# A change to a kernel

A Trainium2 kernel in raw Bass. Each change is traced through the code before it is run; then its result is given, and at the end why.

## The inputs

From the reference program:

~~~python
D_MODEL = 1024
BATCH = 1
SEQ = 256
DEPTH = 2
N_META = 16
EPS = 1e-6
MASK_VALUE = -1e30
SWA_HEADS = 8
SWA_KV_HEADS = 2
SWA_HEAD_DIM = 64
SWA_WINDOW = 128
SWA_BLOCK = 128
MLA_HEADS = 8
MLA_Q_LORA = 384
MLA_KV_LORA = 256
MLA_NOPE_DIM = 64
MLA_ROPE_DIM = 32
MLA_V_DIM = 64
MLA_QUERY_BLOCK = 128
ROPE_THETA = 10000.0
ATTN_ALIGN = 128
ATTN_SPLITS = (SWA_HEADS * SWA_HEAD_DIM, SWA_KV_HEADS * SWA_HEAD_DIM, SWA_KV_HEADS * SWA_HEAD_DIM,
               MLA_Q_LORA, MLA_KV_LORA, MLA_ROPE_DIM)
ATTN_IN = sum(ATTN_SPLITS)
ATTN_MIX = SWA_HEADS * SWA_HEAD_DIM + MLA_HEADS * MLA_V_DIM
GLA_HEADS = 4
GLA_KEY_DIM = D_MODEL // 2
GLA_VALUE_DIM = D_MODEL
GLA_HEAD_K = GLA_KEY_DIM // GLA_HEADS
GLA_HEAD_V = GLA_VALUE_DIM // GLA_HEADS
GLA_GATE_RANK = 16
GLA_GATE_TAU = 16.0
GLA_CHUNK = 64
GLA_SPLITS = (GLA_KEY_DIM, GLA_KEY_DIM, GLA_VALUE_DIM, GLA_VALUE_DIM, GLA_GATE_RANK)
GLA_IN = sum(GLA_SPLITS)
PEER_N_KEYS = 128
PEER_EXPERTS = PEER_N_KEYS ** 2
def setup_inputs(seed: int = 0) -> dict:
    key = jax.random.key(seed)
    ks = jax.random.split(key, 22)
    def nrm(i, shape, scale):
        return jax.random.normal(ks[i], shape, jnp.float32) * scale
    NA, NG = N_ATTN_LAYERS, N_GLA_LAYERS
    return {
        "x": nrm(0, (BATCH, SEQ, D_MODEL), 1.0),
        "meta_tokens": nrm(1, (N_META, D_MODEL), 1.0),
        "attn_norm": 1.0 + nrm(2, (NA, D_MODEL), 0.02),
        "attn_w_in": nrm(3, (NA, D_MODEL, ATTN_IN), D_MODEL ** -0.5),
        "mla_q_norm": 1.0 + nrm(4, (NA, MLA_Q_LORA), 0.02),
        "mla_w_uq": nrm(5, (NA, MLA_Q_LORA, MLA_HEADS * (MLA_NOPE_DIM + MLA_ROPE_DIM)), MLA_Q_LORA ** -0.5),
        "mla_kv_norm": 1.0 + nrm(6, (NA, MLA_KV_LORA), 0.02),
        "mla_w_ukv": nrm(7, (NA, MLA_KV_LORA, MLA_HEADS * (MLA_NOPE_DIM + MLA_V_DIM)), MLA_KV_LORA ** -0.5),
        "swa_sinks": nrm(8, (NA, SWA_HEADS), 0.5),
        "attn_w_out": nrm(9, (NA, ATTN_MIX, D_MODEL), ATTN_MIX ** -0.5),
        "gla_norm": 1.0 + nrm(10, (NG, D_MODEL), 0.02),
        "gla_w_in": nrm(11, (NG, D_MODEL, GLA_IN), D_MODEL ** -0.5),
        "gla_w_gate": nrm(12, (NG, GLA_GATE_RANK, GLA_KEY_DIM), GLA_GATE_RANK ** -0.5),
        "gla_b_gate": nrm(13, (NG, GLA_KEY_DIM), 0.1),
        "gla_out_norm": 1.0 + nrm(14, (NG, GLA_HEAD_V), 0.02),
        "gla_w_out": nrm(15, (NG, GLA_VALUE_DIM, D_MODEL), GLA_VALUE_DIM ** -0.5),
        "ffn_norm": 1.0 + nrm(16, (DEPTH, D_MODEL), 0.02),
        "peer_w_query": nrm(17, (DEPTH, D_MODEL, PEER_HEADS * PEER_KEY_DIM), D_MODEL ** -0.5),
        "peer_sub_keys": nrm(18, (DEPTH, 2, PEER_N_KEYS, PEER_KEY_DIM // 2), (PEER_KEY_DIM // 2) ** -0.5),
        "peer_u": nrm(19, (DEPTH, PEER_EXPERTS, D_MODEL), D_MODEL ** -0.5),
        "peer_v": nrm(20, (DEPTH, PEER_EXPERTS, D_MODEL), (PEER_HEADS * PEER_TOPK) ** -0.5),
        "final_norm": 1.0 + nrm(21, (D_MODEL,), 0.02),
    }
def setup_inputs(seed=0):
    import zlib
    import numpy as np
    out = dict(_drawn_inputs(seed))
    spreads = {}
    factors = {'attn_norm': 5.688,
     'mla_q_norm': 8.0,
     'mla_kv_norm': 8.0,
     'swa_sinks': 64.0,
     'gla_norm': 2.686,
     'gla_out_norm': 19.144,
     'ffn_norm': 31.117,
     'final_norm': 7.555}
    for name, (base, spread) in spreads.items():
        noise = np.random.default_rng([zlib.crc32(name.encode()), seed]).standard_normal(out[name].shape)
        drawn = base * np.exp(spread * noise) if base else spread * noise
        out[name] = __import__('jax').numpy.asarray(drawn.astype(out[name].dtype))
    for name, factor in factors.items():
        out[name] = (out[name] * factor).astype(out[name].dtype)
    return out
~~~

## The kernel

This version passes the check below. Parts that the changes do not touch are left out, as marked.

~~~python
import numpy as np
import concourse.bass as bass
from concourse import mybir
from contextlib import ExitStack
F32 = mybir.dt.float32
U32 = mybir.dt.uint32
ALU = mybir.AluOpType
ACT = mybir.ActivationFunctionType
AX = mybir.AxisListType.X
P = 128
D = 1024
KC = D // P
N_META, SEQ = 16, 256
NB = 3
ROWS = NB * P
PAD = ROWS - N_META - SEQ
LIVE = ROWS - PAD
EPS = 1e-6
NEG = -1e30
HEADS = 16
HALF = HEADS // 2
HD = 64
QD = 96
ROPE = 16
Q_LORA, KV_LORA = 384, 256
WINDOW = 128
GH, GK, GV = 4, 128, 256
GKD, GVD, RANK = GH * GK, GH * GV, 16
TAU = 16.0
CHUNK = 64
TOPK, N_KEYS, PH = 16, 128, 8
EXPERTS = N_KEYS * N_KEYS
U_RING, V_RING = 7, 10
WSLOTS = 2
GATHERED = [(0, 0, 0)] + [(layer, b, x) for layer in range(2) for b in (1, 2) for x in range(PH)]
TILES = len(GATHERED)
SHARE = (1, 5, 9)
LEAD = 4
ADD_BEHIND = LEAD + 2
GAIN_PART = 32
HEAD_GROUPS = ((0,), (1, 2, 3), (4, 5, 6, 7))
CONST_PARTS = [("ident", P), ("pick", P), ("place", P), ("iota", TOPK), ("tri", P), ("after", P),
               ("chunks", 2), ("neghalf", 8), ("cos", NB * ROPE), ("sin", NB * ROPE), ("mask_swa", 432), ("mask_mla", 432)]
CONST_AT = {}
_at = 0
for _n, _w in CONST_PARTS:
    CONST_AT[_n] = (_at, _w)
    _at += _w
CONST_COLS = _at
LIVE_CONSTS = CONST_AT["cos"][0]
SCORE_AT = {2: (0, 272), 0: (272, 16), 1: (288, 144)}
SCORES = 432
LIVE_AT = (0, N_META, N_META + P)
def constants():
    c = np.zeros((P, CONST_COLS), np.float32)
    def put(name, a):
        at, w = CONST_AT[name]
        c[:, at:at + w] = a.reshape(P, w)
    i = np.arange(P)
    put("ident", np.eye(P, dtype=np.float32))
    put("pick", (PAD + i[None] // PH == i[:, None]).astype(np.float32))
    put("place", (PAD + i[:, None] // PH == i[None]).astype(np.float32))
    put("iota", np.broadcast_to(np.arange(TOPK, dtype=np.float32), (P, TOPK)))
    same = i[:, None] // CHUNK == i[None] // CHUNK
    put("tri", (same & (i[:, None] <= i[None])).astype(np.float32))
    put("after", (same & (i[:, None] > i[None])).astype(np.float32))
    put("chunks", (i[:, None] // CHUNK == np.arange(2)[None]).astype(np.float32))
    put("neghalf", np.full((P, 8), -0.5, np.float32))
    inv = np.float32(10000.0) ** (-np.arange(0, 2 * ROPE, 2, dtype=np.float32) / np.float32(2 * ROPE))
    pos = np.stack([i + at for at in LIVE_AT], axis=1).astype(np.float32)
    ang = (pos[:, :, None] * inv[None, None]).astype(np.float32)
    put("cos", np.cos(ang))
    put("sin", np.sin(ang))
    for name, window in (("mask_swa", WINDOW), ("mask_mla", ROWS)):
        m = np.zeros((P, SCORES), np.float32)
        for b, (at, w) in SCORE_AT.items():
            q, k = (LIVE_AT[b] + i)[:, None], np.arange(w)[None]
            m[:, at:at + w] = np.where(((k <= q) & (q - k < window)) | ((b == 0) & (i[:, None] >= N_META)), 0.0, NEG)
        put(name, m)
    return c
class Steps:
    def __init__(self, eng, sem):
        self.eng, self.sem, self.n = eng, sem, 0
    def did(self, ins):
        ins.then_inc(self.sem, 1)
        self.n += 1
    def settle(self):
        self.eng.wait_ge(self.sem, self.n)
    def chain(self, ins):
        self.did(ins)
        self.settle()
def gain_units(n):
    return [("gain", n, i) for i in range(2)]
def query_group(x):
    return next(n for n, heads in enumerate(HEAD_GROUPS) if x in heads)
def early_gla_units(b):
    return [("tr_gla", b, i) for i in range(2)] + [("g1T", b), ("la", b), ("after", b)]
def gla_units(full, rest):
    return (
        [("tr_gla", full, i) for i in range(2)] + [("g1T", full), ("gk", full)] + [("gk", b) for b in rest]
        + [("la", full), ("gq", full), ("gv", full, 0), ("after", full), ("cum", full), ("decay", full), ("tr_qd", full), ("tr_kd", full)]
        + [("gv", b, 0) for b in rest] + [("att", full), ("gv", full, 1)] + [("gv", b, 1) for b in rest] + [("gr", full, 0)]
        + [("st", b, i) for b in rest for i in range(2)] + [("u0", full, i) for i in range(2)]
        + [("o", full, i) for i in range(2)] + [("gr", full, 1)] + [("u1", full, i) for i in range(2)]
        + gain_units(3 if full == 1 else 5) + [("tr_go", full, i) for i in range(2)] + [("go", full, i) for i in range(2)]
        + [("tr_ffn1", full, i) for i in range(2)] + [("pq1", full, n) for n in range(len(HEAD_GROUPS))]
        + gain_units(4 if full == 1 else 6))
def gla_weights(full, rest):
    last = rest[-1] if rest else full
    return [(("gk", full), ("gk", last)), (("gq", full), ("gq", full)), (("gv0", full), ("gv", last, 0)),
            (("gv1", full), ("gv", last, 1)), (("gr0", full), ("gr", full, 0)), (("gr1", full), ("gr", full, 1)),
            (("gla_out0", full), ("go", full, 0)), (("gla_out1", full), ("go", full, 1)),
            (("wq1_0", full), ("pq1", full, 1)), (("wq1_1", full), ("pq1", full, 2))]
META_UNITS = [("tr_meta", 0), ("tr_meta", 1), ("pq_rows", 0), ("pq_rows", 1), ("pq_T",)]
def query_units(b):
    return [("tr_ffn0", b, i) for i in range(2)] + (gain_units(2) if b == 2 else []) + [("pq0", b, n) for n in range(len(HEAD_GROUPS))]
UNITS = (
    gain_units(0) + [("tr_attn", b, i) for b in range(NB) for i in range(2)] + [(n, b) for n in ("mid", "low", "qa") for b in range(NB)]
    + [(n, b, i) for n in ("tr_low", "uq", "ukv") for b in range(NB) for i in range(2)] + [("sk", 0), ("sk", 1)]
    + [("tr_o", 0, 0), ("tr_o", 0, 1), ("ao", 0, 0), ("ao", 0, 1)] + gain_units(1) + [("tr_o", b, i) for b in (1, 2) for i in range(2)]
    + META_UNITS + [("ao", 1, 0), ("ao", 1, 1)] + query_units(1)
    + [("ao", 2, 0), ("ao", 2, 1)] + query_units(2)
    + early_gla_units(0) + gla_units(1, [0]) + gla_units(2, []))
UNIT_AT = {u: n for n, u in enumerate(UNITS)}
assert len(UNIT_AT) == len(UNITS)
WEIGHTS = [("in_mid", ("mid", 2)), ("in_low", ("low", 2)), ("in_qa", ("qa", 2)), ("uq", ("uq", 2, 1)), ("ukv", ("ukv", 2, 1)),
           ("attn_out0", ("ao", 2, 0)), ("attn_out1", ("ao", 2, 1))]
WEIGHTS += gla_weights(1, [0]) + gla_weights(2, [])
GROUP_AT = {g: n for n, (g, _) in enumerate(WEIGHTS)}
UNIT_BANKS = (5, 6, 7)
def build(nc, io):
    ctx = ExitStack()
    with ctx:
        def sb(name, shape, dt=F32):
            return ctx.enter_context(nc.sbuf_tensor(name, shape, dt))
        def sem(name):
            return ctx.enter_context(nc.semaphore(name))
        h = sb("h", [P, NB, D])
        hn = sb("hn", [P, NB, D])
        hT = sb("hT", [P, KC, ROWS])
        gain = sb("gain", [P, D])
        qT = sb("qT", [P, 2, PH, P])
        skT = sb("skT", [P, 2, 2 * N_KEYS])
        con = sb("con", [P, LIVE_CONSTS])
        wring = sb("wring", [P, WSLOTS, KC * 512])
        arena = sb("arena", [P, (U_RING + V_RING) * D + TOPK * P])
        gws = sb("gws", [P, 10128])
        small = sb("small", [P, 64])
        g1w = sb("g1w", [P, KC, RANK])
        rows512 = sb("rows512", [48, 512])
        wgate, gain_rows = rows512[0:32, :], rows512[GAIN_PART:48, :]
        onorm = sb("onorm", [P, GV])
        def part(t, at, *shape):
            n = int(np.prod(shape))
            ap = t[:, at:at + n]
            if len(shape) == 1:
                return ap
            names = "abcd"[:len(shape)]
            return ap.rearrange(f"p ({' '.join(names)}) -> p {' '.join(names)}", **dict(zip(names, shape)))
        def const(name):
            at, w = CONST_AT[name]
            return con[:, at:at + w]
        ident = const("ident")
        bank = ctx.enter_context(nc.psum_tensor("bank", [P, 8 * 512], F32))
        def bk(n, a=0, b=512):
            return bank[:, n * 512 + a:n * 512 + b]
        at = 0
        def take(*shape):
            nonlocal at
            ap = part(arena, at, *shape)
            at += int(np.prod(shape))
            return ap
        v_all = take(NB, HEADS, HD)
        low = take(NB, Q_LORA + KV_LORA + 2 * ROPE)
        acon = take(CONST_COLS - LIVE_CONSTS)
        q_stage = take(2, NB, QD)
        k_stage = take(2, NB, QD)
        qT_head = take(2, LIVE)
        kT_head = take(2, LIVE)
        prob = take(2, SCORES)
        probT = take(2, NB * P)
        sink = take(HEADS)
        low_gain = take(Q_LORA + KV_LORA)
        stat = take(2, 16)
        rt = take(4 * NB * HALF * ROPE)
        assert at <= (U_RING + V_RING) * D + TOPK * P, at
        wq0 = part(gws, 0, 2, KC, 512)
        q_rows = part(gws, 2 * KC * 512, D)
        q_meta = part(gws, 2 * KC * 512 + D, P)
        q_all = part(gws, 0, NB, HEADS, QD)
        k_all = part(gws, NB * HEADS * QD, NB, HEADS, QD)
        q_swa, q_mla = q_all[:, :, 0:HALF, 0:HD], q_all[:, :, HALF:HEADS, :]
        k_mla = k_all[:, :, HALF:HEADS, :]
        masks = acon[:, 2 * NB * ROPE:]
        def acst(name):
            a, w = CONST_AT[name]
            return acon[:, a - LIVE_CONSTS:a - LIVE_CONSTS + w]
        urow = part(arena, 0, U_RING, D)
        vrow = part(arena, U_RING * D, V_RING, D)
        wdiag = part(arena, (U_RING + V_RING) * D, TOPK, P)
        top = sb("top", [P, 2, TOPK])
        top_i = sb("top_i", [P, 2, TOPK], U32)
        top_f = sb("top_f", [P, 2, TOPK])
        pairs = sb("pairs", [P, 2 * TOPK * TOPK])
        cand = pairs[:, 0:256]
        cand_rest = pairs[:, 256:512]
        onehot = part(pairs, 0, 2 * TOPK, TOPK)
        rest = part(pairs, 256, 2, N_KEYS)
        best = sb("best", [P, TOPK])
        best_j = sb("best_j", [P, TOPK], U32)
        digit = sb("digit", [P, 2, TOPK], U32)
        digit_f = sb("digit_f", [P, 2, TOPK])
        picked = sb("picked", [P, 2, TOPK])
        idx = sb("idx", [P, 4, TOPK], U32)
        dots = sb("dots", [P, 2, TOPK])
        gl = sb("gl", [P, TOPK])
        gate_e = sb("gate_e", [P, 2, TOPK])
        z = sb("z", [P, 2, 4])
        wgt = sb("wgt", [P, 2, TOPK])
        xnow = bank[:, 0:1024]
        score = bk(2, 0, 256)
        yacc = bank[:, 1536:2560]
        gat = 0
        def gtake(*shape):
            nonlocal gat
            ap = part(gws, gat, *shape)
            gat += int(np.prod(shape))
            return ap
        gq = gtake(GKD)
        gk = gtake(2, GKD)
        gv = gtake(2, GVD)
        gr = gtake(GVD)
        la = gtake(2, GKD)
        ex = gtake(2, GKD)
        qdT = gtake(GKD)
        kdT = gtake(GKD)
        state0 = gtake(GH, GV)
        state1 = gtake(GH, GV)
        g1T = gtake(2, P)
        dec = gtake(2 * GH)
        gms = gtake(8)
        assert gat <= 10128, gat
        kd = la[:, 0, :]
        atm = la[:, 1, :]
        og = ex.rearrange("p s n -> p (s n)")
        sq = la.rearrange("p s n -> p (s n)")
        x_in = sem("x_in")
        con_in = sem("con_in")
        small_in = sem("small_in")
        rows_in = sem("rows_in")
        wq0_in = sem("wq0_in")
        w_in = [sem(f"w_in{i}") for i in range(WSLOTS)]
        filled = [sem(f"filled{i}") for i in UNIT_BANKS]
        emptied = [sem(f"emptied{i}") for i in UNIT_BANKS]
        d_step = sem("d_step")
        norm_ms = sem("norm_ms")
        norm_rs = sem("norm_rs")
        hn_ready = sem("hn_ready")
        low_ready = sem("low_ready")
        heads_ready = sem("heads_ready")
        staged = sem("staged")
        transposed = sem("transposed")
        qT_ready = sem("qT_ready")
        kT_ready = sem("kT_ready")
        scored = sem("scored")
        masked = sem("masked")
        nm_ready = sem("nm_ready")
        probs_ready = sem("probs_ready")
        p_transposed = sem("p_transposed")
        pt_low = sem("pt_low")
        pt_high = sem("pt_high")
        pv_done = sem("pv_done")
        o_taken = sem("o_taken")
        minus_abs = sem("minus_abs")
        gate_exp1 = sem("gate_exp1")
        state1_ready = sem("state1_ready")
        gate_log = sem("gate_log")
        decay_ready = sem("decay_ready")
        kd_ready = sem("kd_ready")
        kend_ready = sem("kend_ready")
        silu_tanh = sem("silu_tanh")
        og_ready = sem("og_ready")
        den_ready = sem("den_ready")
        u_in = [sem(f"u_in{i}") for i in range(U_RING)]
        v_in = [sem(f"v_in{i}") for i in range(V_RING)]
        u_used = sem("u_used")
        v_mixed = sem("v_mixed")
        v_added = sem("v_added")
        idx_ready = sem("idx_ready")
        go = {e: sem(f"go_{e}") for e in ("pool", "act", "dve", "pe")}
        rows_zero = sem("rows_zero")
        sk_zero = sem("sk_zero")
        x_ready = sem("x_ready")
        scores_ready = sem("scores_ready")
        scores_taken = sem("scores_taken")
        best_ready = sem("best_ready")
        gate_exp = sem("gate_exp")
        dots_ready = sem("dots_ready")
        gelu_ready = sem("gelu_ready")
        wgt_ready = sem("wgt_ready")
        diag_ready = sem("diag_ready")
        y_added = sem("y_added")
        out_done = sem("out_done")
        def at_least(eng, semaphore, n):
            if not (isinstance(n, int) and n <= 0):
                eng.wait_ge(semaphore, n)
        def pipeline(eng, head_step):
            head_step(0, 0, 0, (0, 1, 2))
            for latent in range(2):
                with eng.Fori(3 * latent, 3 * latent + 3) as j:
                    head_step(2 * j + 1, 1, latent)
                    head_step(2 * j + 2, 0, latent)
            head_step(HEADS - 3, 1, 1)
            head_step(HEADS - 2, 0, 1, (-1, 0, 1))
            head_step(HEADS - 1, 1, 1, (-1, 0))
            head_step(HEADS, 0, 1, (-1,))
        KEY_BLOCKS = [(2, 1), (2, 2), (1, 1)]
        def live_parts(b):
            return P if b else N_META
        def unit_bank(u):
            return UNIT_BANKS[UNIT_AT[u] % 3]
        def wait_filled(eng, u):
            n = UNIT_AT[u]
            eng.wait_ge(filled[n % 3], n // 3 + 1)
        def wait_emptied(eng, u):
            n = UNIT_AT[u]
            eng.wait_ge(emptied[n % 3], n // 3 + 1)
        def is_emptied(ins, u):
            ins.then_inc(emptied[UNIT_AT[u] % 3], 1)
        PASSES = {1: [0, 1], 2: [2]}
        def place_of(b, full):
            return int(b != full)
        def nth_gate(b):
            return b + 1
        FIRST = {1: 10, 2: 18}
        OUT_NORM = {1: 8, 2: 11}
        EARLY = 4
        TENSOR_AT = ((7, 11, 12, 15), (1, 2, 5, 9), (2, 3, 8, 9, 12), (0, 4, 6, 10, 12), (2, 6, 10), (0, 3, 12), (0, 5, 9, 12))
        VECTOR_AT = ((5, 10), (8, 12), (4, 14), (12,), (3, 6, 10), (10, 12), ())
        SCALAR_AT = ((3,), (0, 2, 3), (0, 2), (0, 1, 2), (0, 1, 2), (0,), (0, 1), (0,))
        EARLY_TENSOR_AT = ((7, 11), (1, 9))
        EARLY_VECTOR_AT = ((5, 10), (8, 12))
        EARLY_SCALAR_AT = ((3,), (0, 2), (0,))
        def mixer_turn(i):
            for b, first in FIRST.items():
                if 0 <= i - first < len(SCALAR_AT):
                    return b, i - first
            return None, 0
        def by_vector(g):
            return SHARE if mixer_turn(g + 1)[0] and mixer_turn(g + 1)[1] < len(TENSOR_AT) else ()
        def by_tensor(g):
            return [k for k in range(TOPK) if k not in by_vector(g)]
        MIXED, ADDED = [0], [0]
        for g in range(TILES):
            MIXED.append(MIXED[-1] + len(by_tensor(g)))
            ADDED.append(ADDED[-1] + len(by_vector(g)))
        def wait_second_used(eng, g, k):
            if k in by_vector(g):
                eng.wait_ge(v_added, ADDED[g] + by_vector(g).index(k) + 1)
            else:
                eng.wait_ge(v_mixed, MIXED[g] + by_tensor(g).index(k) + 1)
        def u_slot(g, k):
            return (TOPK * g + k) % U_RING
        def v_slot(g, k):
            return (TOPK * g + k) % V_RING
        def wait_landed(eng, kind, g, k):
            landed, ring = ((u_in, U_RING), (v_in, V_RING))[kind]
            n = TOPK * g + k
            eng.wait_ge(landed[n % ring], 16 * (n // ring + 1))
        block = ctx.enter_context(nc.Block())
        GAIN_ROW = (0, 4, 2, 6, 2, 6, 8)
        NORMS = [(0, b) for b in range(3)] + [(1, b) for b in range(3)] + [(2, 0), (2, 1), (3, 1), (4, 2), (5, 2), (6, 1), (6, 2)]
        def wait_normed(eng, n, b):
            eng.wait_ge(hn_ready, NORMS.index((n, b)) + 1)
        @block.sync
        def _(sp):
            sp.dma_start(h[PAD:P, 0, :], io["meta_tokens"]).then_inc(x_in, 16)
            sp.dma_start(h[:, 1:3, :], io["x"].rearrange("a (b p) d -> p (a b) d", p=P)).then_inc(x_in, 16)
            sp.dma_start(ident, io["consts"][:, 0:P]).then_inc(rows_in, 16)
            for r, source in ((0, io["attn_norm"]), (2, io["gla_norm"]), (4, io["ffn_norm"]), (8, io["final_norm"])):
                sp.dma_start(gain_rows[r:r + 2 * source.shape[0], :], source.rearrange("l (i c) -> (l i) c", i=2)).then_inc(rows_in, 16)
            sp.dma_start(con[:, P:], io["consts"][:, P:LIVE_CONSTS]).then_inc(con_in, 16)
            sources = {
                "in_qa": (io["attn_w_in"][0, :, 0:512], KC), "in_mid": (io["attn_w_in"][0, :, 512:1024], KC),
                "in_low": (io["attn_w_in"][0, :, 1024:1440], KC),
                "uq": (io["mla_w_uq"][0], Q_LORA // P), "ukv": (io["mla_w_ukv"][0], KV_LORA // P),
            }
            for i in range(2):
                c = slice(512 * i, 512 * i + 512)
                sources[f"attn_out{i}"] = (io["attn_w_out"][0, :, c], KC)
                for full in PASSES:
                    sources[f"gla_out{i}", full] = (io["gla_w_out"][0, :, c], KC)
                    sources[f"wq1_{i}", full] = (io["peer_w_query"][1, :, c], KC)
                    sources[f"gv{i}", full] = (io["gla_w_in"][0, :, 1024 + 512 * i:1536 + 512 * i], KC)
                    sources[f"gr{i}", full] = (io["gla_w_in"][0, :, 2048 + 512 * i:2560 + 512 * i], KC)
                    sources[("gq", "gk")[i], full] = (io["gla_w_in"][0, :, c], KC)
            def load_group(n):
                if n >= WSLOTS:
                    wait_filled(sp, WEIGHTS[n - WSLOTS][1])
                src, kc = sources[WEIGHTS[n][0]]
                w = src.shape[1]
                sp.dma_start(part(wring[:, n % WSLOTS, :], 0, kc, w),
                             src.rearrange("(k p) n -> p k n", p=P)).then_inc(w_in[n % WSLOTS], 16)
            load_group(0)
            sp.dma_start(acon, io["consts"][:, LIVE_CONSTS:CONST_COLS]).then_inc(small_in, 16)
            sp.dma_start(low_gain[:, 0:Q_LORA], io["mla_q_norm"].broadcast_to([P, Q_LORA])).then_inc(small_in, 16)
            sp.dma_start(low_gain[:, Q_LORA:], io["mla_kv_norm"].broadcast_to([P, KV_LORA])).then_inc(small_in, 16)
            sp.dma_start(sink[:, 0:HALF], io["swa_sinks"].broadcast_to([P, HALF])).then_inc(small_in, 16)
            for layer in range(2):
                sp.dma_start(cand[:, P * layer:P * layer + P].rearrange("n (s d) -> n s d", s=2),
                             io["peer_sub_keys"][layer].rearrange("s n d -> n s d")).then_inc(small_in, 16)
            load_group(1)
            sp.dma_start(g1w[:, :, :], io["gla_w_in"][0, :, 3072:3088].rearrange("(k p) n -> p k n", p=P)).then_inc(small_in, 16)
            sp.dma_start(wgate[0:RANK, :], io["gla_w_gate"][0]).then_inc(small_in, 16)
            sp.dma_start(wgate[RANK:RANK + 1, :], io["gla_b_gate"]).then_inc(small_in, 16)
            sp.dma_start(onorm[:, :], io["gla_out_norm"].broadcast_to([P, GV])).then_inc(small_in, 16)
            for n in range(2, len(WEIGHTS)):
                name = WEIGHTS[n][0]
                load_group(n)
                if name == "attn_out1":
                    sp.wait_ge(staged, 2 * HEADS)
                    for i in range(2):
                        sp.dma_start(wq0[:, i], io["peer_w_query"][0, :, 512 * i:512 * i + 512].rearrange("(k p) n -> p k n", p=P))\
                            .then_inc(wq0_in, 16)
            for i in range(2):
                wait_normed(sp, 6, i + 1)
                sp.dma_start(io["out"][0, P * i:P * i + P, :], hn[:, i + 1, :]).then_inc(out_done, 16)
            sp.wait_ge(out_done, 32)
        @block.gpsimd
        def _(pool):
            n_root = [0]
            def root(ap_in, ap_out, w):
                n_root[0] += 1
                pool.wait_ge(norm_ms, n_root[0])
                nc.gpsimd.tensor_tensor(ap_out, ap_in, const("neghalf")[:, 0:w], ALU.pow).then_inc(norm_rs, 1)
            for t in (low[:, 0], q_all[:, 0], k_all[:, 0], q_all[:, 1:3, 0:HALF, HD:QD], k_all[:, 1:3, 0:HALF, HD:QD]):
                nc.gpsimd.memset(t, 0.0).then_inc(rows_zero, 1)
            pool.wait_ge(con_in, 16)
            root(small[:, 0:3], small[:, 3:6], 3)
            root(small[:, 6:12], small[:, 12:18], 6)
            def stage(hh, par):
                pool.wait_ge(transposed, hh + 1)
                pool.sem_inc(go["pool"], 1)
                nc.gpsimd.tensor_copy(q_stage[:, par], q_all[:, :, hh, :]).then_inc(staged, 1)
                nc.gpsimd.tensor_copy(k_stage[:, par], k_all[:, :, hh, :]).then_inc(staged, 1)
            for kind in range(2):
                pool.wait_ge(heads_ready, kind + 1)
                with pool.Fori(kind * HALF // 2, kind * HALF // 2 + HALF // 2) as j:
                    for par in range(2):
                        stage(2 * j + par, par)
            root(small[:, 0:1], small[:, 3:4], 1)
            def gather(kind, g, k):
                layer = GATHERED[g][0]
                n = TOPK * g + k
                if kind == 0:
                    at_least(pool, u_used, n - U_RING + 1)
                elif n >= V_RING:
                    wait_second_used(pool, (n - V_RING) // TOPK, (n - V_RING) % TOPK)
                table, ring, landed = ((io["peer_u"], urow, u_in), (io["peer_v"], vrow, v_in))[kind]
                slot = n % (U_RING, V_RING)[kind]
                nc.gpsimd.indirect_dma_start(
                    out=ring[:, slot, :], out_offset=None, in_=table.rearrange("l e d -> (l e) d"),
                    in_offset=bass.IndirectOffsetOnAxis(ap=idx[:, g % 4, k:k + 1], axis=0)).then_inc(landed[slot], 16)
            def chosen(g):
                pool.wait_ge(idx_ready, g + 1)
            def small_root(b):
                root(small[:, b:b + 1], small[:, 3 + b:4 + b], 1)
            chosen(0)
            for k in range(U_RING):
                gather(0, 0, k)
            small_root(1)
            for k in range(U_RING, TOPK):
                gather(0, 0, k)
            for k in range(8):
                gather(1, 0, k)
            chosen(1)
            for k in range(TOPK):
                gather(0, 1, k)
                if k < 8:
                    gather(1, 0, k + 8)
            for i in range(2, TILES + 1):
                full, turn = mixer_turn(i)
                if i < TILES:
                    chosen(i)
                for k in range(TOPK):
                    if i < TILES:
                        gather(0, i, k)
                    if k >= LEAD:
                        gather(1, i - 1, k - LEAD)
                    elif i > 2:
                        gather(1, i - 2, TOPK - LEAD + k)
                    if k == 13 and i in (2, EARLY, 26):
                        small_root({2: 2, EARLY: 0, 26: 1}[i])
                    if k == 13 and full and turn == 0 or k == 15 and full and turn == 5:
                        small_root(full)
                    if k == 11 and full and turn == 4:
                        root(gms[:, 0:4], gms[:, 4:8], 4)
            for k in range(TOPK - LEAD, TOPK):
                gather(1, TILES - 1, k)
            small_root(2)
        @block.tensor
        def _(pe):
            pe.sem_inc(transposed, 2)
            pe.sem_inc(p_transposed, 2)
            def begin(u):
                n = UNIT_AT[u]
                if n >= 3:
                    pe.wait_ge(emptied[n % 3], n // 3)
                return UNIT_BANKS[n % 3]
            def end(ins, u):
                ins.then_inc(filled[UNIT_AT[u] % 3], 1)
            def transposes(u, sources, width=P, parts=P):
                b = begin(u)
                for i, src in enumerate(sources):
                    last = nc.tensor.transpose(bank[0:width, b * 512 + i * parts:b * 512 + (i + 1) * parts], src, ident[0:parts, 0:parts])
                end(last, u)
            def weights(name):
                n = GROUP_AT[name]
                pe.wait_ge(w_in[n % WSLOTS], 16 * (n // WSLOTS + 1))
                return wring[:, n % WSLOTS, :]
            def project(u, w, lhs, n_k, width, parts=P):
                b = begin(u)
                for k in range(n_k):
                    last = nc.tensor.matmul(bank[0:parts, b * 512:b * 512 + width], lhs(k), w(k), start=(k == 0), stop=(k == n_k - 1))
                end(last, u)
            def rows_T(b):
                return lambda k: hT[:, k, b * P:b * P + P]
            def live_T(b, first=0):
                return lambda k: hT[:, first + k, max(b * P, PAD):b * P + P]
            def tr_stream(name, n, b, src=None):
                src = src or (lambda c: hn[:, b, c * P:c * P + P])
                if n is not None:
                    wait_normed(pe, n, b)
                for half in range(2):
                    transposes((name, b, half), [src(4 * half + i) for i in range(4)])
            def group_cols(w, width):
                v = part(w, 0, KC, width)
                return lambda k: v[:, k, :]
            def spread_gains(n):
                for i in range(2):
                    u = begin(("gain", n, i))
                    row = GAIN_PART + GAIN_ROW[n] + i
                    pick_row = ident[GAIN_PART:GAIN_PART + 10, row:row + 1].broadcast_to([10, P])
                    end(nc.tensor.matmul(bk(u), pick_row, gain_rows[0:10, :], start=True, stop=True), ("gain", n, i))
            pe.wait_ge(rows_in, 80)
            spread_gains(0)
            pe.wait_ge(con_in, 16)
            for b in range(NB):
                tr_stream("tr_attn", 0, b)
            for name, u, width in (("in_mid", "mid", 512), ("in_low", "low", 416), ("in_qa", "qa", 512)):
                w = weights(name)
                for b in range(NB):
                    if name == "in_mid":
                        for half in range(2):
                            wait_emptied(pe, ("tr_attn", b, half))
                    project((u, b), group_cols(w, width), live_T(b), KC, width, live_parts(b))
            pe.wait_ge(low_ready, 1)
            for b in range(NB):
                for half, cs in enumerate((range(0, 4), range(4, 5))):
                    n = live_parts(b)
                    transposes(("tr_low", b, half), [low[0:n, b, c * P:c * P + P] for c in cs], parts=n)
            w = part(weights("uq"), 0, Q_LORA // P, HALF * QD)
            for b in range(NB):
                for half in range(2):
                    wait_emptied(pe, ("tr_low", b, half))
                for half in range(2):
                    project(("uq", b, half), lambda k: w[:, k, 384 * half:384 * half + 384], live_T(b), 3, 384,
                            live_parts(b))
            def transpose_qk(hh, par):
                pe.wait_ge(staged, 2 * hh + 2)
                at_least(pe, qT_ready, hh)
                at_least(pe, kT_ready, hh)
                pe.sem_inc(go["pe"], 1)
                for i, st in enumerate((q_stage, k_stage)):
                    for b in range(NB):
                        n, a = live_parts(b), i * 512 + LIVE_AT[b]
                        last = nc.tensor.transpose(bank[0:QD, a:a + n], st[0:n, par, b, :], ident[0:n, 0:n])
                last.then_inc(transposed, 1)
            def head_scores(hh, par):
                pe.wait_ge(qT_ready, hh + 1)
                pe.wait_ge(kT_ready, hh + 1)
                at_least(pe, masked, NB * hh)
                pe.sem_inc(go["pe"], 1)
                for b in (2, 0, 1):
                    a, w = SCORE_AT[b]
                    last = nc.tensor.matmul(bk(2, a, a + w), qT_head[0:QD, par, LIVE_AT[b]:LIVE_AT[b] + P],
                                            kT_head[0:QD, par, 0:w], start=True, stop=True)
                last.then_inc(scored, 1)
            def transpose_probs(hh, par):
                pe.wait_ge(probs_ready, hh + 1)
                pe.wait_ge(pt_low, hh + 1)
                pe.wait_ge(pt_high, hh + 1)
# ... lines 593 to 636 left out
            def out_project(b, i):
                project(("ao", b, i), group_cols(weights(f"attn_out{i}"), 512), rows_T(b), KC, 512)
# ... lines 639 to 674 left out
            def scores(g):
                layer, b, x = GATHERED[g]
                if g:
                    wait_emptied(pe, (f"pq{layer}", b, query_group(x)))
                at_least(pe, scores_taken, g)
                nc.tensor.matmul(score, qT[:, b - 1, x, :] if g else q_meta[:, :], skT[:, layer, :], start=True, stop=True)\
                    .then_inc(scores_ready, 1)
# ... lines 682 to 696 left out
            def gate_rows(b):
                for i in range(2):
                    wait_emptied(pe, ("tr_gla", b, i))
                u = begin(("g1T", b))
                for k in range(KC):
                    last = nc.tensor.matmul(bank[0:RANK, u * 512:u * 512 + P], g1w[:, k, :], hT[:, k, b * P:b * P + P], start=(k == 0), stop=(k == KC - 1))
                end(last, ("g1T", b))
            def gate_logits(b, full):
                wait_emptied(pe, ("g1T", b))
                u = begin(("la", b))
                end(nc.tensor.matmul(bk(u), g1T[0:RANK + 1, place_of(b, full), :], wgate[0:RANK + 1, :], start=True, stop=True), ("la", b))
            def gates_after(b, full):
                pe.wait_ge(decay_ready, nth_gate(b))
                u = begin(("after", b))
                end(nc.tensor.matmul(bk(u), const("after"), la[:, place_of(b, full), :], start=True, stop=True), ("after", b))
# ... lines 712 to 722 left out
                def gproject(u, name, b):
                    project(u, group_cols(weights((name, full)), 512), rows_T(b), KC, 512)
# ... lines 725 to 843 left out
            chunks = iter(())
            for i in range(1, TILES + 1):
                full, turn = mixer_turn(i)
                if full and turn == 0:
# ... lines 848 to 854 left out
                for k in range(TOPK):
# ... lines 856 to 863 left out
                    if k in at:
                        next(chunks)
                    if k == 3 and i + 2 < TILES and not late:
                        scores(i + 2)
                    if k == 4 and full and turn == 6:
# ... lines 869 to 872 left out
        def _(act):
            def copy_unit(u, dst, src=None, width=512, parts=P):
                b = unit_bank(u)
                wait_filled(act, u)
                is_emptied(nc.scalar.activation(dst, bank[0:parts, b * 512:b * 512 + width] if src is None else src(b),
                                                ACT.Copy), u)
            def take_T(name, b, chunks=((0, 4), (4, 8)), tokens=P):
                for half, (c0, c1) in enumerate(chunks):
                    n = c1 - c0
                    copy_unit((name, b, half), hT[:, c0:c1, b * P + P - tokens:b * P + P],
                              lambda u: bk(u, 0, n * tokens).rearrange("p (c n) -> p c n", c=n))
            def take_gains(n):
                if n:
                    act.wait_ge(hn_ready, NORMS.index(next(x for x in NORMS if x[0] == n)))
                for i in range(2):
                    u = ("gain", n, i)
                    copy_unit(u, gain[:, 512 * i:512 * i + 512])
# ... lines 890 to 902 left out
            def take_qT(hh, par):
                act.wait_ge(transposed, hh + 3)
                nc.scalar.activation(qT_head[0:QD, par, :], bank[0:QD, 0:LIVE], ACT.Copy).then_inc(qT_ready, 1)
            def take_probT(hh):
                act.wait_ge(p_transposed, hh + 3)
                nc.scalar.activation(probT[:, 0], bk(4, 0, NB * P), ACT.Copy).then_inc(pt_low, 1)
# ... lines 909 to 917 left out
            def head_step(i, par, latent, live=range(-1, 3)):
                if 2 in live:
                    take_qT(i + 2, par)
                if 1 in live:
                    exps(i + 1, 1 - par)
                if 0 in live:
                    take_probT(i)
# ... lines 925 to 931 left out
            def meta_queries():
                for half in range(2):
                    copy_unit(("tr_meta", half), hT[:, 4 * half:4 * half + 4, 0:P], lambda u: bk(u).rearrange("p (c n) -> p c n", c=4))
                for i in range(2):
                    copy_unit(("pq_rows", i), q_rows[0:N_META, 512 * i:512 * i + 512], parts=N_META)
                copy_unit(("pq_T",), q_meta[:, :].rearrange("p (t h) -> p h t", h=PH), lambda u: bk(u, 0, P).rearrange("p (h t) -> p h t", h=PH))
            def take_rows(g):
                layer, b, _ = GATHERED[g]
                wait_normed(act, ((1, 1), (3, 5))[layer][b - 1], b)
                act.wait_ge(u_used, TOPK * g)
                nc.scalar.activation(xnow, hn[:, b, :], ACT.Copy).then_inc(x_ready, 1)
            def take_queries(layer, b, n):
                first, width = HEAD_GROUPS[n][0], len(HEAD_GROUPS[n]) * P
                copy_unit((f"pq{layer}", b, n), qT[:, b - 1, first:first + len(HEAD_GROUPS[n]), :].rearrange("p h n -> p (h n)"), width=width)
            def gate_exps(g):
                act.wait_ge(best_ready, g + 1)
                zs = z[:, g % 2, :]
                nc.scalar.activation(gate_e[:, g % 2, :], best[:, :], ACT.Exp, bias=zs[:, 0:1], accum_out=zs[:, 1:2]).then_inc(gate_exp, 1)
            def gelus(g):
                act.wait_ge(dots_ready, g + 1)
                nc.scalar.activation(gl[:, :], dots[:, g % 2, :], ACT.Gelu_apprx_tanh).then_inc(gelu_ready, 1)
# ... lines 953 to 962 left out
            def take_g(u, dst, scale=1.0):
                wait_filled(act, u)
                is_emptied(nc.scalar.activation(dst, bk(unit_bank(u)), ACT.Copy, scale=scale), u)
            def take_gate_rows(b, full):
                copy_unit(("g1T", b), g1T[0:RANK, place_of(b, full), :], width=P, parts=RANK)
            def gate_logs(b, full):
                e = ex[:, place_of(b, full), :]
                act.wait_ge(minus_abs, nth_gate(b))
                nc.scalar.activation(e, e, ACT.Exp).then_inc(gate_exp1, 1)
                act.wait_ge(gate_exp1, nth_gate(b))
                nc.scalar.activation(e, e, ACT.Ln, bias=1.0).then_inc(gate_log, 1)
            def take_after(b, full):
                u = ("after", b)
                wait_filled(act, u)
                is_emptied(nc.scalar.activation(ex[:, place_of(b, full), :], bk(unit_bank(u)), ACT.Exp), u)
# ... lines 978 to 1053 left out
            pieces = iter(())
            for i in range(1, TILES + 1):
                full, turn = mixer_turn(i)
                if full and turn == 0:
# ... lines 1058 to 1071 left out
                if i == 3:
                    take_queries(0, 2, 0)
                if i + 1 < TILES:
                    gate_exps(i + 1)
                if 2 in at:
# ... lines 1077 to 1082 left out
                if i == 3:
                    take_queries(0, 2, 1)
                if i < TILES:
                    gelus(i)
                if i + 1 < TILES and GATHERED[i + 1][2] == 0:
                    take_rows(i + 1)
        @block.vector
        def _(dve):
# ... lines 1091 to 1093 left out
            def unit_ap(u, a=0, b=512):
                wait_filled(dve, u)
                return bk(unit_bank(u), a, b)
            def squares(src, junk, out):
                steps.did(v.tensor_tensor_reduce(out=junk, in0=src, in1=src, scale=1.0, scalar=0.0, op0=ALU.mult,
                                                 op1=ALU.add, accum_out=out))
            def mean(ap, width):
                steps.did(v.tensor_scalar(ap, ap, 1.0 / width, EPS, ALU.mult, ALU.add))
            def roots():
                n_norm[0] += 1
                steps.settle()
                dve.sem_inc(norm_ms, 1)
                dve.wait_ge(norm_rs, n_norm[0])
# ... lines 1107 to 1114 left out
            def norm_rows(n, blocks):
                dve.wait_ge(norm_rs, n_norm[0])
                for i in range(2):
                    wait_emptied(dve, ("gain", n, i))
                for b in blocks:
                    v.scalar_tensor_tensor(out=hn[:, b, :], in0=h[:, b, :], scalar=small[:, 3 + b:4 + b], in1=gain[:, :],
                                           op0=ALU.mult, op1=ALU.mult).then_inc(hn_ready, 1)
            def norm(n, blocks):
                norm_sums(blocks)
                norm_rows(n, blocks)
# ... lines 1125 to 1197 left out
            def take_kT(hh, par):
                dve.wait_ge(transposed, hh + 3)
                v.tensor_copy(kT_head[0:QD, par, :], bank[0:QD, 512:512 + LIVE]).then_inc(kT_ready, 1)
# ... lines 1201 to 1212 left out
            def denominators(hh, par):
                dve.wait_ge(probs_ready, hh + 1)
                at_least(dve, o_taken, hh)
                dve.sem_inc(go["dve"], 1)
                v.tensor_tensor(stat[:, par, 12:15], stat[:, par, 6:9], stat[:, par, 9:12], ALU.add).then_inc(den_ready, 1)
                dve.wait_ge(den_ready, 2 * hh + 1)
                v.reciprocal(stat[:, par, 12:15], stat[:, par, 12:15]).then_inc(den_ready, 1)
            def take_values(hh, par):
                dve.wait_ge(den_ready, 2 * hh + 2)
                dve.wait_ge(pv_done, hh + 1)
                dve.sem_inc(go["dve"], 1)
                v.tensor_tensor(hn[:, :, bass.ds(hh * HD, HD)], bk(6, 0, NB * HD).rearrange("p (b d) -> p b d", b=NB),
                                stat[:, par, 12:15].unsqueeze(2).broadcast_to([P, NB, HD]), ALU.mult).then_inc(o_taken, 1)
            def take_probT(hh):
                dve.wait_ge(p_transposed, hh + 3)
                v.tensor_copy(probT[0:N_META, 1], bank[0:N_META, 2560:2560 + NB * P]).then_inc(pt_high, 1)
# ... lines 1229 to 1257 left out
            def add_to_h(u, b, i):
                hs = h[:, b, 512 * i:512 * i + 512]
                is_emptied(v.tensor_tensor(hs, hs, unit_ap(u), ALU.add), u)
            def mixed_attention(b):
                for i in range(2):
                    add_to_h(("ao", b, i), b, i)
                for i in range(2):
                    wait_emptied(dve, ("ao", b, i))
                norm_sums([b])
            def best16(vals, rest_ap, values, indices):
                steps.chain(v.max(values[:, 0:8], vals))
                steps.did(v.match_replace(rest_ap, values[:, 0:8], vals, -3e38))
                steps.did(v.max_index(indices[:, 0:8], values[:, 0:8], vals))
                steps.settle()
                steps.chain(v.max(values[:, 8:16], rest_ap))
                steps.chain(v.max_index(indices[:, 8:16], values[:, 8:16], rest_ap))
# ... lines 1274 to 1312 left out
            def dot(g, k):
# ... lines 1314 to 1319 left out
                if g and k - ADD_BEHIND in by_vector(g - 1):
                    add_second(g - 1, k - ADD_BEHIND)
            def add_second(g, k):
                b = GATHERED[g][1]
                wait_landed(dve, 1, g, k)
                at_least(dve, v_added, ADDED[g] + by_vector(g).index(k))
                v.scalar_tensor_tensor(out=h[:, b, :], in0=vrow[:, v_slot(g, k), :], scalar=wgt[:, g % 2, k:k + 1], in1=h[:, b, :],
                                       op0=ALU.mult, op1=ALU.add).then_inc(v_added, 1)
            def dotted(g):
                dve.wait_ge(gate_exp, g + 1)
                zs = z[:, g % 2, :]
                steps.did(v.reciprocal(zs[:, 2:3], zs[:, 1:2]))
                dve.wait_ge(u_used, TOPK * (g + 1))
                dve.sem_inc(dots_ready, 1)
            def weigh(g):
                zs = z[:, g % 2, :]
                if g >= 2:
                    dve.wait_ge(diag_ready, MIXED[g - 1])
                    at_least(dve, v_added, ADDED[g - 1])
                steps.settle()
                dve.wait_ge(gelu_ready, g + 1)
                v.scalar_tensor_tensor(out=wgt[:, g % 2, :], in0=gate_e[:, g % 2, :], scalar=zs[:, 2:3], in1=gl[:, :],
                                       op0=ALU.mult, op1=ALU.mult).then_inc(wgt_ready, 1)
                dve.wait_ge(wgt_ready, g + 1)
            def add_experts(g):
                b = GATHERED[g][1]
                dve.wait_ge(v_mixed, MIXED[g + 1])
                at_least(dve, v_added, ADDED[g + 1])
                v.tensor_tensor(h[:, b, :], h[:, b, :], yacc, ALU.add).then_inc(y_added, 1)
                dve.wait_ge(y_added, (g + PH - 1) // PH + 1)
            def next_state(u, out, before, x, c):
                src = unit_ap(u)[:, (x % 2) * GV:(x % 2) * GV + GV]
                ins = v.scalar_tensor_tensor(out=out[:, x, :], in0=before[:, x, :], scalar=dec[:, 2 * x + c:2 * x + c + 1],
                                             in1=src, op0=ALU.mult, op1=ALU.add)
                if x % 2:
                    is_emptied(ins, u)
# ... lines 1356 to 1364 left out
            def gate_decays(b, full):
                l, e = la[:, place_of(b, full), :], ex[:, place_of(b, full), :]
                dve.wait_ge(gate_log, nth_gate(b))
                v.scalar_tensor_tensor(out=l, in0=e, scalar=-1.0 / TAU, in1=l, op0=ALU.mult, op1=ALU.add).then_inc(decay_ready, 1)
# ... lines 1369 to 1393 left out
                    k = gk[:, place_of(b, full), :]
                    wait_emptied(dve, ("after", b))
                    wait_emptied(dve, ("gk", b))
                    v.tensor_tensor(k, k, ex[:, place_of(b, full), :], ALU.mult).then_inc(kend_ready, 1)
                yield
                u = ("att", full)
                is_emptied(v.tensor_tensor(atm.rearrange("p (h n) -> p h n", h=GH), unit_ap(u).rearrange("p (h n) -> p h n", h=GH),
                                           const("tri").unsqueeze(1).broadcast_to([P, GH, P]), ALU.mult), u)
                yield
                wait_emptied(dve, ("att", full))
                for b in rest:
                    for i in range(2):
                        wait_emptied(dve, ("st", b, i))
                for x in range(GH):
                    next_state(("u0", full, x // 2), state1, state0, x, 0)
                wait_emptied(dve, ("u0", full, 1))
                dve.sem_inc(state1_ready, 1)
                yield
                wait_emptied(dve, ("o", full, 1))
                for x in range(GH):
                    c = slice(x * GV, x * GV + GV)
                    squares(og[:, c], sq[:, c], gms[:, x:x + 1])
                steps.settle()
                mean(gms[:, 0:4], GV)
                n_norm[0] += 1
                steps.settle()
                dve.sem_inc(norm_ms, 1)
                yield
                for x in range(GH):
                    next_state(("u1", full, x // 2), state0, state1, x, 1)
                wait_emptied(dve, ("u1", full, 1))
                yield
                dve.wait_ge(silu_tanh, full)
                steps.chain(v.scalar_tensor_tensor(out=gr, in0=sq, scalar=1.0, in1=gr, op0=ALU.add, op1=ALU.mult))
                dve.wait_ge(norm_rs, n_norm[0])
                for x in range(GH):
                    c = slice(x * GV, x * GV + GV)
                    steps.did(v.scalar_tensor_tensor(out=og[:, c], in0=og[:, c], scalar=gms[:, 4 + x:5 + x], in1=onorm[:, :],
                                                     op0=ALU.mult, op1=ALU.mult))
                steps.settle()
                v.tensor_tensor(og, og, gr, ALU.mult).then_inc(og_ready, 1)
                yield
                for i in range(2):
                    add_to_h(("go", full, i), full, i)
                for i in range(2):
                    wait_emptied(dve, ("go", full, i))
                norm_sums([full])
                yield
                norm_rows(3 if full == 1 else 5, [full])
                yield
            for i in range(2):
                add_to_h(("ao", 0, i), 0, i)
            for i in range(2):
                wait_emptied(dve, ("ao", 0, i))
            norm(1, [0])
            wait_emptied(dve, ("sk", 0))
            wait_emptied(dve, ("sk", 1))
            choose_keys(0)
            choose_experts(0)
            mixed_attention(1)
            norm_rows(1, [1])
            for k in range(TOPK):
                dot(0, k)
            dotted(0)
            choose_keys(1)
            weigh(0)
            choose_experts(1)
            pieces = iter(())
            for i in range(1, TILES):
                full, turn = mixer_turn(i)
                if full and turn == 0:
                    pieces = mixer(full)
                if i == EARLY:
                    pieces = early_gates(0, 1)
                at = VECTOR_AT[turn] if full and turn < len(VECTOR_AT) else ()
                if 0 <= i - EARLY < len(EARLY_VECTOR_AT):
                    at = EARLY_VECTOR_AT[i - EARLY]
                keys_at, experts_at = (9, 11) if full and turn == 6 else (1, 4)
                for k in range(TOPK):
                    dot(i, k)
                    if k == 1 and i > 1:
                        weigh(i - 1)
                    if k == keys_at and i + 1 < TILES:
                        choose_keys(i + 1)
                    if k == experts_at and i + 1 < TILES:
                        choose_experts(i + 1)
                    if k == 5 and (i == 2 or i > 2 and GATHERED[i - 2][2] == PH - 1):
                        add_experts(i - 2)
                    if k in at:
                        next(pieces)
                    if k == 5 and i == 2:
                        mixed_attention(2)
                    if k == 10 and i == 2:
                        norm_rows(1, [2])
                    if k == 5 and i == 26:
                        norm_sums([1])
                    if k == 10 and i == 26:
                        norm_rows(6, [1])
                dotted(i)
            weigh(TILES - 1)
            add_experts(TILES - 1)
            norm(6, [2])
SMALL_LOADS = 10
_INS = ["x", "meta_tokens", "attn_norm", "attn_w_in", "mla_q_norm", "mla_w_uq", "mla_kv_norm", "mla_w_ukv", "swa_sinks",
        "attn_w_out", "gla_norm", "gla_w_in", "gla_w_gate", "gla_b_gate", "gla_out_norm", "gla_w_out", "ffn_norm",
        "peer_w_query", "peer_sub_keys", "peer_u", "peer_v", "final_norm"]
def kernel(**inputs):
    import concourse.bacc as bacc
    from concourse.bass_utils import run_bass_kernel_spmd
    nc = bacc.Bacc("TRN2", target_bir_lowering=False, num_devices=1)
    arrays = {n: np.ascontiguousarray(inputs[n]) for n in _INS}
    arrays["final_norm"] = arrays["final_norm"].reshape(1, D)
    arrays["consts"] = constants()
    io = {n: nc.dram_tensor(n, a.shape, mybir.dt.from_np(a.dtype), kind="ExternalInput").ap() for n, a in arrays.items()}
    io["out"] = nc.dram_tensor("out", (1, SEQ, D), F32, kind="ExternalOutput").ap()
    build(nc, io)
    r = run_bass_kernel_spmd(nc, [arrays], core_ids=[0])
    return r.results[0]["out"]
~~~

## The check

Each version is built for the chip and then run in the instruction-level simulator with its race detector on. The run must end, and the outputs must be finite and agree with the reference within bounds. A version can fail by a data race, a semaphore race, a deadlock, NaN or inf, wrong values, a read of memory that it has not written, or a refusal by the build. The simulator fills memory that was never written with NaN and refuses most reads of bytes that still belong to an earlier tile.

## Change 1, to the kernel above

~~~diff
--- before.py
+++ after.py
@@ -150,6 +150,7 @@
         rows512 = sb("rows512", [48, 512])
         wgate, gain_rows = rows512[0:32, :], rows512[GAIN_PART:48, :]
         onorm = sb("onorm", [P, GV])
+        spacer = sb("spacer", [P, (TILES + 1) * TOPK])
         def part(t, at, *shape):
             n = int(np.prod(shape))
             ap = t[:, at:at + n]
@@ -489,6 +490,7 @@
                         gather(1, i - 1, k - LEAD)
                     elif i > 2:
                         gather(1, i - 2, TOPK - LEAD + k)
+                    nc.gpsimd.memset(spacer[:, TOPK * i + k:TOPK * i + k + 1], 0.0)
                     if k == 13 and i in (2, EARLY, 26):
                         small_root({2: 2, EARLY: 0, 26: 1}[i])
                     if k == 13 and full and turn == 0 or k == 15 and full and turn == 5:
~~~

### Trace

1. The diff, hunk by hunk.
 - Hunk 1 allocates `spacer = sb("spacer", [P, (TILES + 1) * TOPK])`, a new F32 SBUF tensor placed after `onorm` and before the `top` … `wgt` tensors.
 - Hunk 2 adds `nc.gpsimd.memset(spacer[:, TOPK * i + k:TOPK * i + k + 1], 0.0)` in the Pool gather loop, once per (i, k), without a semaphore. No PSUM bank is touched.

2. Index range. `GATHERED` has 1 + 2·2·8 = 33 entries, so `TILES` = 33 and `spacer` is [128, 544].
 - First trip, i=2, k=0: column 32.
 - Middle trip, i=17, k=5: column 277.
 - Last trip, i=33, k=15: 16·33+15 = 543, the last column.
 Every slice is inside the tensor. Columns 0 to 31 are never written, but nothing reads `spacer` at all, so no NaN can come from it.

3. Is the memset legal and ordered? It is a Pool write of fp32 [128, 1] into SBUF. The Trainium skill's GPSIMD page lists memset among that engine's operations and forbids only PSUM. Each column is written once, so no two memsets share bytes, even where Q7 cores run ahead of each other. No other printed line names `spacer`. Nothing here can race.

4. Do the neighbours on Pool change? Before the memset stand `gather(0, i, k)` and `gather(1, i - 1, k - LEAD)`, whose waits are `u_used`, `v_mixed` or `v_added`. After it come `small_root` and `root(gms...)`, which wait on `norm_ms`. The memset waits on nothing and increments nothing, so `n_root`, `norm_rs` and the landed counts `16 * (n // ring + 1)` keep their values. For i=33 there is no gather of kind 0, and at k=0 the branch `i > 2` gathers tile 31, row 12, as before. The change adds no wait that could close a cycle. It costs Pool time only.

5. Does the new tensor fit? 544 · 4 = 2176 bytes per partition. The total can be formed, because every `sb(...)` line of `build` is printed. In fp32 words per partition:
 - `h`, `hn`, `hT`: 3 · 3072 = 9216.
 - `gain` 1024, `qT` 2048, `skT` 512: running total 12800.
 - `con`: `LIVE_CONSTS` = 128·3 + 16 + 128·2 + 2 + 8 = 666: total 13466.
 - `wring`: 2 · 4096 = 8192: total 21658.
 - `arena`: 17 · 1024 + 16 · 128 = 19456: total 41114.
 - `gws` 10128: total 51242.
 - `small` 64, `g1w` 128, `rows512` 512, `onorm` 256: total 52202.
 - `top`, `top_i`, `top_f` 96, `pairs` 512: total 52810.
 - `best`, `best_j` 32, `digit`, `digit_f`, `picked` 96, `idx` 64: total 53002.
 - `dots` 32, `gl` 16, `gate_e` 32, `z` 8, `wgt` 32: total 53122.
 In bytes this is 53122 · 4 = 212488 before the change.

6. What is the limit? The Trainium skill's SBUF page gives 224 KiB active per partition on trn2, less 16 KiB of DMA-descriptor scratch, so about 208 KiB usable. That is 229376 − 16384 = 212992 bytes. The old kernel leaves 212992 − 212488 = 504 bytes. The new total is 212488 + 2176 = 214664, which is 1672 bytes over. Padding of `con` (2664 bytes) could only widen the gap.

7. Can anything hand the bytes back? `sb` does `ctx.enter_context(nc.sbuf_tensor(...))`, and `ctx` stays open over the whole of `build`. So `spacer` does not share space with `arena`, `gws` or any other tensor; only the `part`, `take` and `gtake` views overlay existing bytes. Could the scratch be given up? The page ties it to SWDGE, and this kernel issues `nc.gpsimd.indirect_dma_start` for every expert row, so the rings are in use. The page writes "≈208 KiB", which leaves a small doubt about the exact figure. The old total sits 504 bytes under it, which agrees with that figure.

8. Weighing. The memset itself is in bounds, unread, legal for Pool and without effect on any semaphore. The allocation, however, takes the partition past its usable size by 1672 bytes, and this is met while the kernel is being built, before any instruction runs. The bodies left out, such as `mix` and `choose_experts`, do not bear on it. The forecast is that the build refuses the kernel for lack of SBUF space, most likely at one of the small tensors allocated after `spacer`.

Verdict before the run: the build refuses it (chance of passing: 5 in 100).

### Result

The version was refused by the build.

~~~text
AssertionError: ran out of SBUF while allocating tensor pairs (dt.float32[128, 512]); need 2048B, have 1440B (base=227904, top=229344)
  line 1511, in kernel: build(nc, io)
  line 205, in build: pairs = sb("pairs", [P, 2 * TOPK * TOPK])
  line 135, in sb: return ctx.enter_context(nc.sbuf_tensor(name, shape, dt))
~~~

## Trying a fix

Step 6 found it: `spacer` costs 2176 bytes per partition, so `pairs` needs 2048B and has 1440B. A repair must supply 512 separate words without new space; `rows512` already reserves 512 columns on every partition and uses only 48 rows.

~~~diff
--- before.py
+++ after.py
@@ -148,8 +148,8 @@
         small = sb("small", [P, 64])
         g1w = sb("g1w", [P, KC, RANK])
-        rows512 = sb("rows512", [48, 512])
+        rows512 = sb("rows512", [P, 512])
         wgate, gain_rows = rows512[0:32, :], rows512[GAIN_PART:48, :]
         onorm = sb("onorm", [P, GV])
-        spacer = sb("spacer", [P, (TILES + 1) * TOPK])
+        spacer = rows512[64:P, :]
         def part(t, at, *shape):
             n = int(np.prod(shape))
@@ -491,5 +491,5 @@
                     elif i > 2:
                         gather(1, i - 2, TOPK - LEAD + k)
-                    nc.gpsimd.memset(spacer[:, TOPK * i + k:TOPK * i + k + 1], 0.0)
+                    nc.gpsimd.memset(spacer[:, TOPK * (i - 2) + k:TOPK * (i - 2) + k + 1], 0.0)
                     if k == 13 and i in (2, EARLY, 26):
                         small_root({2: 2, EARLY: 0, 26: 1}[i])
~~~

The tensor keeps its 2048 bytes per partition, so the space total returns to that of the passing kernel. Columns run from 0 to 511, each written once on partitions 64 to 127, while `wgate` and `gain_rows` stay within partitions 0 to 47. The new risk is a race report on the shared tensor, but DMAs into `wgate` already run beside reads of `gain_rows`. No semaphore count changes, so a pass is likely. Chance of passing: 90 in 100.

The patched version failed with a data race.

~~~text
RaceCondition: Serialization hazard (Pool instruction with Q7 core 0 writing SBUF partitions 64-79 then Pool instruction with Q7 core 4 writing SBUF partitions 64-79): the earlier instruction is Pool instruction #132 and engine Pool is only synchronized with Pool instructions through #53 when the current instruction issues; two Q7 cores both reading, or both writing, the same 16 SBUF partitions at the same time can corrupt data and hang the Pool engine (seen on trn2 hardware). Make the Pool engine wait for the earlier instruction's completion before it issues the current one.
Earlier instruction:
I-525 :  PL Memset out=[dt.float32@rows512_set+32781:[[512, 64], [1, 1]]] mode=Const constant=0 
Current instruction:
[cut]
~~~

### A second try, on top of the first

The first fault is gone: the kernel now builds. The patch fell short, because its view starts at partition 64 and Q7 cores count from an operand's start. Offset 32781 is 64 * 512 + 13, the memset of `i` = 2, `k` = 13; core 0 writes partitions 64-79. The next compute instruction in Pool's order is likely `small_root(2)`, the cut line's probable owner, on `small` from partition 0, where core 4 writes 64-79. Pool is synchronized only through #53. A repair must start at partition 0, as the printed Pool compute operands do, within the few bytes left: step 5's 504, less padding. One full-height column suffices if each rewrite waits for the memset before it, which a semaphore of its own supplies without touching another count.

~~~diff
--- before.py
+++ after.py
@@ -148,8 +148,8 @@
         small = sb("small", [P, 64])
         g1w = sb("g1w", [P, KC, RANK])
-        rows512 = sb("rows512", [P, 512])
+        rows512 = sb("rows512", [48, 512])
         wgate, gain_rows = rows512[0:32, :], rows512[GAIN_PART:48, :]
         onorm = sb("onorm", [P, GV])
-        spacer = rows512[64:P, :]
+        spacer = sb("spacer", [P, 1])
         def part(t, at, *shape):
             n = int(np.prod(shape))
@@ -291,4 +291,5 @@
         go = {e: sem(f"go_{e}") for e in ("pool", "act", "dve", "pe")}
         rows_zero = sem("rows_zero")
+        spaced = sem("spaced")
         sk_zero = sem("sk_zero")
         x_ready = sem("x_ready")
@@ -491,5 +492,6 @@
                     elif i > 2:
                         gather(1, i - 2, TOPK - LEAD + k)
-                    nc.gpsimd.memset(spacer[:, TOPK * (i - 2) + k:TOPK * (i - 2) + k + 1], 0.0)
+                    at_least(pool, spaced, TOPK * (i - 2) + k)
+                    nc.gpsimd.memset(spacer[:, 0:1], 0.0).then_inc(spaced, 1)
                     if k == 13 and i in (2, EARLY, 26):
                         small_root({2: 2, EARLY: 0, 26: 1}[i])
~~~

Every memset now starts at partition 0, so each core stays on its own 16 partitions, as in `small_root`. Before memset n the wait asks for the n increments already issued, so rewrites of the column are ordered and no wait depends on another engine. The last wait asks for 511, below the 528 that `u_used` can reach. Space grows by one padded column. The new risks are one more semaphore and those few bytes; both look small. Chance of passing: 92 in 100.

The patched version passed the check.

The run confirms the start at partition 0 and the waited-for rewrites; the patched version was not run on a chip. It cures both faults and gives up the separate columns and the overlap between successive memsets. No run tested the `spaced` wait alone, so its need is unproven.

"must supply 512 separate words" is false: one word of new space passed. "A repair must start at partition 0" is too strict: the message asks only that Pool wait for the earlier instruction's completion, so a view from partition 64 with such waits is another remedy, which no run tested. "step 5's 504" is step 6's figure, and 320 bytes were left.

## Why change 1 failed

Each allocation must fit between the base and the top; the allocator states this when it refuses. The kernel above fitted with 320 bytes to spare, and `ctx`, open for the whole of `build`, returns none. The build refuses the version, so no program exists.

Before the change, every printed Pool compute operand started at partition 0, which kept each core on its own partitions.

The trace in hindsight. The forecast was right, for the right cause; steps 5 and 6 decided it by adding up the bytes.

Recounted, 212488 bytes before the change and 2176 for `spacer` hold. Two figures of step 6, repeated in steps 7 and 8, are false against the message of the build: "leaves 212992 − 212488 = 504 bytes" should be 320, and "1672 bytes over" should be 1856. The difference of 184 bytes is 32 at the top (229344, not 229376), likely 24 of padding on `con`, and 128 at the base that the message does not explain.

Step 8's "one of the small tensors allocated after `spacer`" is right about the place but loose about the size: `pairs`, at 2048 bytes, is the largest of them.

The result settles the doubt in step 7 about the usable size. Step 7's "only the `part`, `take` and `gtake` views overlay existing bytes" leaves out plain slices such as `wgate` and `cand`, which take no new bytes either. The patched version fits and passes with a memset at every (i, k), but that memset rewrites one column behind a wait. The memset as first written, to separate columns and without a wait, never ran, so its harmlessness rests on steps 2 to 4.

To carry over. When a change adds an SBUF tensor to a kernel whose tensors all stay allocated, add up the bytes per partition against the usable size, allowing for padding and reserved bytes, before studying what the new instruction does.
